# A change to a kernel

A Trainium2 kernel in raw Bass. Each change is traced through the code before it is run; then its result is given, and at the end why.

## The inputs

From the reference program:

~~~python
D_MODEL = 2048
BATCH = 1
SEQ = 256
DEPTH = 2
N_A_LAYERS = DEPTH // 2
N_B_LAYERS = DEPTH - N_A_LAYERS
MLA_HEADS = 16
Q_LORA = 512
KV_LORA = 512
QK_NOPE = 128
QK_ROPE = 64
QK_HEAD = QK_NOPE + QK_ROPE
V_HEAD = 128
MLA_WIDTH = MLA_HEADS * V_HEAD
A_IN_COLS = Q_LORA + KV_LORA + QK_ROPE + MLA_WIDTH
ROPE_THETA = 10000.0
Q_BLOCK = 128
DIL_GROUPS = ((128, 1), (512, 4), (2048, 16))
N_GROUPS = 3
DIL_HEADS = 16
DIL_HEAD_DIM = 128
DIL_WIDTH = DIL_HEADS * DIL_HEAD_DIM
B_Q_COLS = N_GROUPS * DIL_WIDTH
B_IN_COLS = B_Q_COLS + DIL_WIDTH
KV_SHARED_COLS = 2 * N_GROUPS * DIL_WIDTH
LOOKBACK = 128
BAND_BLK = 128
ALIBI_MAX = 8.0
EPS = 1e-6
NEG_INF = -1e30
kernel_name = "yoco_mla_dilated_alibi_hybrid"
_drawn_inputs = setup_inputs
def setup_inputs(seed: int = 0) -> dict:
    key = jax.random.key(seed)
    ks = jax.random.split(key, 20)
    f32 = jnp.float32
    def w(k, shape, fan_in):
        return jax.random.normal(k, shape, f32) * (fan_in ** -0.5)
    def gain(k, shape):
        return 1.0 + 0.02 * jax.random.normal(k, shape, f32)
    nA, nB = N_A_LAYERS, N_B_LAYERS
    return {
        "x": jax.random.normal(ks[0], (BATCH, SEQ, D_MODEL), f32),
        "a_ln": gain(ks[1], (nA, D_MODEL)),
        "a_w_in": w(ks[2], (nA, D_MODEL, A_IN_COLS), D_MODEL),
        "a_ln_q": gain(ks[3], (nA, Q_LORA)),
        "a_w_q_up": w(ks[4], (nA, Q_LORA, MLA_HEADS * QK_HEAD), Q_LORA),
        "a_ln_kv": gain(ks[5], (nA, KV_LORA)),
        "a_w_kv_up": w(ks[6], (nA, KV_LORA, MLA_HEADS * (QK_NOPE + V_HEAD)), KV_LORA),
        "a_q_norm": gain(ks[7], (nA, QK_HEAD)),
        "a_k_norm": gain(ks[8], (nA, QK_HEAD)),
        "a_w_o": w(ks[9], (nA, MLA_WIDTH, D_MODEL), MLA_WIDTH),
        "kv_ln": gain(ks[10], (D_MODEL,)),
        "kv_w": w(ks[11], (D_MODEL, KV_SHARED_COLS), D_MODEL),
        "kv_k_norm": gain(ks[12], (N_GROUPS, DIL_HEAD_DIM)),
        "b_ln": gain(ks[13], (nB, D_MODEL)),
        "b_w_in": w(ks[14], (nB, D_MODEL, B_IN_COLS), D_MODEL),
        "b_q_norm": gain(ks[15], (nB, N_GROUPS, DIL_HEAD_DIM)),
        "b_w_o": w(ks[16], (nB, DIL_WIDTH, D_MODEL), DIL_WIDTH),
    }
def setup_inputs(seed=0):
    import zlib
    import numpy as np
    out = dict(_drawn_inputs(seed))
    spreads = {}
    factors = {'a_ln': 8.0,
     'a_ln_q': 8.0,
     'a_ln_kv': 8.0,
     'a_q_norm': 8.0,
     'a_k_norm': 8.0,
     'kv_ln': 8.0,
     'kv_k_norm': 8.0,
     'b_ln': 8.0,
     'b_q_norm': 8.0}
    for name, (base, spread) in spreads.items():
        noise = np.random.default_rng([zlib.crc32(name.encode()), seed]).standard_normal(out[name].shape)
        drawn = base * np.exp(spread * noise) if base else spread * noise
        out[name] = __import__('jax').numpy.asarray(drawn.astype(out[name].dtype))
    for name, factor in factors.items():
        out[name] = (out[name] * factor).astype(out[name].dtype)
    return out
~~~

## The kernel

This version passes the check below. Parts that the changes do not touch are left out, as marked.

~~~python
from contextlib import ExitStack
import numpy as np
import concourse.bass as bass
from concourse import mybir
F32 = mybir.dt.float32
F32R = mybir.dt.float32r
ALU = mybir.AluOpType
# ... lines 8 to 13 stand in the diff
TILES = SEQ // P
HEADS = 16
PAIRS = HEADS // 2
LORA = 512
LC = LORA // P
ROPE = 64
HALF = ROPE // 2
QK = P + ROPE
GROUPS = 3
EPS = 1e-6
NEG = -1e30
# ... lines 25 to 31 stand in the diff
OUT_STEPS = 32
IN_STEPS = 2 * 8 + 1
MLA_0 = IN_STEPS
OUT_A_0 = MLA_0 + MLA_STEPS * PAIRS
B_0 = OUT_A_0 + OUT_STEPS
# ... lines 37 to 43 left out
OUT_FILLS = 4
OUT_ORDER = [(j, q) for j in (0, 1) for q in range(7)] + [(0, 7), (1, 7)] + [(j, q) for j in (2, 3) for q in range(8)]
OUT_FILL_END = [max(k for k, (j, _) in enumerate(OUT_ORDER) if j == fill) for fill in range(OUT_FILLS)]
Q01, K01, K2V0, V12, Q2GATE = range(5)
# ... lines 48 to 53 stand in the diff
def mla_round(i, k):
    return i * 6 - 1 + k
# ... lines 56 to 64 left out
    return i * 10 + (B_ROUND_0 - 5) + k
def b_units(s):
# ... lines 67 to 73 stand in the diff
               ("k_group", GROUPS), ("q_group", GROUPS), ("q_rope", ROPE), ("k_rope", ROPE)):
    GAIN_COLS[_n] = (_at, _at + _w)
# ... lines 76 to 79 left out
for _n, _w in (("causal", SEQ), ("cos", TILES * HALF), ("sin", TILES * HALF), ("ropes", 8 * TILES * HALF),
               ("rot_a", TILES * 2 * ROPE), ("rot_b", TILES * 2 * ROPE),
               ("k_pe", TILES * ROPE)):
    CONST_COLS[_n] = (_at, _at + _w)
    _at += _w
# ... lines 85 to 91 stand in the diff
            return ctx.enter_context(nc.sbuf_tensor(name, shape, dt))
        def sem(name):
            return ctx.enter_context(nc.semaphore(name))
        def split_pair(name, shape):
# ... lines 96 to 98 left out
        res = sb("res", [P, KC, SEQ])
        xa = split_pair("xa", [P, KC, SEQ])
        xb = split_pair("xb", [P, KC, SEQ])
        lat = tuple(x[:, 0:2 * LC].rearrange("p (w c) k -> p w c k", w=2) for x in xb)
        oT = split_pair("oT", [P, KC, SEQ])
        ident = sb("ident", [P, P])
# ... lines 105 to 111 left out
        v = sb("v", [P, TILES * 6 * P])
        gate = sb("gate", [P, 2, TILES, 2 * P])
        rows = sb("rows", [P, 2, TILES, 512])
        prob = sb("prob", [P, 2, 512])
# ... lines 116 to 122 stand in the diff
        ms = sb("ms", [P, 8])
        rms = sb("rms", [P, 8])
# ... lines 125 to 130 stand in the diff
        top = sb("top", [P, UNITS])
        top_neg = sb("top_neg", [P, UNITS])
        den = sb("den", [P, UNITS])
        den_inv = sb("den_inv", [P, UNITS])
        acc = ctx.enter_context(nc.psum_tensor("acc", [P, 2, TILES, 512], F32))
        score = ctx.enter_context(nc.psum_tensor("score", [P, 512], F32))
        turn = ctx.enter_context(nc.psum_tensor("turn", [P, 512], F32))
        pv_bank = ctx.enter_context(nc.psum_tensor("pv_bank", [P, 512], F32))
# ... lines 139 to 145 stand in the diff
        def gn(name):
            a, b = GAIN_COLS[name]
            return gain[:, a:b]
# ... lines 149 to 151 left out
        sin = cst("sin").rearrange("p (t d) -> p t d", t=TILES)
# ... lines 153 to 170 stand in the diff
        x_split = sem("x_split")
# ... lines 172 to 180 left out
        tok_sums = sem("tok_sums")
# ... lines 182 to 187 left out
        x_hi = sem("x_hi")
        o_hi = sem("o_hi")
        slot_used = sem("slot_used")
        set_up = sem("set_up")
# ... lines 192 to 199 stand in the diff
        r_half_ready = sem("r_half_ready")
        h_half = sem("h_half")
        h_ready = sem("h_ready")
# ... lines 203 to 229 left out
        og_turned = sem("og_turned")
        o_ready = sem("o_ready")
        mask_begun = sem("mask_begun")
        store_begun = sem("store_begun")
        alibi_ready = sem("alibi_ready")
        stored = sem("stored")
# ... lines 236 to 241 left out
        def _(sp):
            def load_x(m):
                sp.dma_start(x_two(m), xT[:, 2 * m:2 * m + 2]).then_inc(x_loaded[m], 16)
            def load(n, static_n, src, width):
                s = static_n % RING
                if static_n >= RING:
                    sp.wait_ge(lo_ready, step_count(n, static_n) - (RING - 1))
                sp.dma_start(raw[:, s, 0:width], src).then_inc(raw_full[s], 16)
            load_x(0)
            sp.dma_start(gain[:], gains).then_inc(gains_loaded, 16)
            load_x(1)
            for n in range(1, 2 * 8):
# ... lines 254 to 256 left out
                if n == 7:
                    sp.dma_start(ident[:], identity).then_inc(loaded, 16)
                    sp.dma_start(phase[:, 0:N_MLA_CONSTS], consts).then_inc(loaded, 16)
                if 7 <= n < 7 + 2 * TILES:
                    sp.dma_start(tok_parts[n - 7], x_tok[n - 7]).then_inc(tok_loaded[n - 7], 16)
# ... lines 262 to 268 stand in the diff
                for k in range(4):
                    load((i, MLA_STEPS), MLA_0 + 2 + k, w_gate[i, k], STEP)
                for k in range(2):
                    load((i, MLA_STEPS), MLA_0 + 6 + k, w_q[i, k], Q_STEP)
# ... lines 273 to 275 left out
            with sp.Fori(0, PAIRS) as i:
                for s in range(B_STEPS):
                    load((i, B_STEPS), B_0 + s, w_b[i, s], STEP)
            with sp.Fori(0, OUT_STEPS // 8) as j:
# ... lines 280 to 294 stand in the diff
            pool.wait_ge(set_up, SET_UPS)
            def stream_rms(g):
                pool.wait_ge(x_mean, g + 1)
                nc.gpsimd.tensor_tensor(r[:], x_ms[:], mhalf[:, 0:TILES], ALU.pow).then_inc(r_ready, 1)
# ... lines 299 to 312 left out
            pool.sem_inc(alibi_ready, 1)
# ... lines 314 to 330 left out
        def _(act):
            def highs(n, static_n, width=STEP, count=2):
                for k in range(count):
# ... lines 334 to 336 left out
                    if sn >= RING:
                        act.wait_ge(slot_used, step_count(m, sn) - (RING - 1))
# ... lines 339 to 342 left out
                    nc.scalar.activation(w[0][:, s, 0:width], raw[:, s, 0:width], ACT.Copy).then_inc(hi_ready, 1)
            def token_squares(m):
                act.wait_ge(tok_loaded[m], 16)
# ... lines 346 to 354 stand in the diff
            def chain_squares(c, buf, steps, pair, width):
                act.wait_ge(slot_used, steps)
                nc.scalar.activation(rows[:, buf, :, 0:width], acc[:, pair, :, 0:width], ACT.Square)\
# ... lines 358 to 365 left out
            def latent_highs(c, k):
                ln = gn("ln_kv" if c == 0 else "ln_q")
# ... lines 368 to 372 left out
            def unit_exp(U, u, width):
                act.wait_ge(top_ready, U + 1)
                nc.scalar.activation(prob[:, u % 2, 0:width], prob[:, u % 2, 0:width], ACT.Exp,
                                     bias=top_neg[:, u:u + 1], accum_out=den[:, u:u + 1])\
                    .then_inc(prob_ready, 1)
            def unit_turned(rnd, u, width):
                turned(rnd, probT[:, 0:width], width)
# ... lines 380 to 387 stand in the diff
                act.wait_ge(x_loaded[m], 16)
                for c in (2 * m, 2 * m + 1):
                    last = nc.scalar.activation(xa[0][:, c], x_chunk(c), ACT.Copy, scale=gn("a_ln")[:, c:c + 1])
                last.then_inc(x_split, 1)
            act.wait_ge(set_up, SET_UPS)
            nc.scalar.activation(half[:], half[:], ACT.Copy).then_inc(tables_loaded, 1)
            act.wait_ge(gains_loaded, 16)
            act.wait_ge(x_loaded[0], 16)
            nc.scalar.activation(xa[0][:, 0], x_chunk(0), ACT.Copy, scale=gn("a_ln")[:, 0:1]).then_inc(first_x_hi, 1)
            act.wait_ge(first_full, 16)
            nc.scalar.activation(w[0][:, 0, 0:STEP // 2], raw[:, 0, 0:STEP // 2], ACT.Copy).then_inc(first_hi, 1)
            nc.scalar.activation(xa[0][:, 1], x_chunk(1), ACT.Copy, scale=gn("a_ln")[:, 1:2]).then_inc(x_split, 1)
            act.wait_ge(raw_full[0], 16)
            nc.scalar.activation(w[0][:, 0, STEP // 2:STEP], raw[:, 0, STEP // 2:STEP], ACT.Copy).then_inc(hi_ready, 1)
# ... lines 402 to 404 left out
            for n in range(IN_STEPS):
# ... lines 406 to 417 left out
                if n == 16:
                    act.wait_ge(slot_used, IN_STEPS)
                    nc.scalar.activation(pe_T, acc[0:ROPE, 0, 0, 0:SEQ], ACT.Copy).then_inc(pe_T_ready, 1)
# ... lines 421 to 424 left out
            for t in range(TILES):
                last = nc.scalar.activation(k_pe[:, t], score[:, t * ROPE:(t + 1) * ROPE], ACT.Copy,
                                            scale=r[:, t:t + 1])
            last.then_inc(pe_ready, 1)
            for t in range(TILES):
                last = nc.scalar.activation(pe_sq[:, t], score[:, t * ROPE:(t + 1) * ROPE], ACT.Square,
                                            scale=r[:, t:t + 1], accum_out=pe_ss[:, t:t + 1])
            last.then_inc(pe_squares, 1)
            def gate_tanhs(steps, par, pair, col=0):
                act.wait_ge(slot_used, steps)
                for t in range(TILES):
                    last = nc.scalar.activation(gate[:, par, t], acc[:, pair, t, col:col + 2 * P], ACT.Tanh,
                                                scale=r_half[:, t:t + 1])
# ... lines 438 to 485 left out
            for k in range(OUT_STEPS):
                if k == 2:
                    mla_queries_turned(1, mla_round(PAIRS, 0))
                mla_attend(PAIRS, k, 2)
# ... lines 490 to 499 stand in the diff
            def b_attend(i, s):
                if s == 1:
                    turned(b_round(i, 0), qT[:, 1024:1536], 512, q_gain[:, 2:3])
                for stage, u in b_units(s):
                    U = (i - 1) * UNITS + (B_UNIT_0 + u)
                    if stage == 3:
                        unit_store(U, i - 1, u)
                    if stage == 1:
                        unit_turned(b_round(i, 1 + u), u, 512)
                    if stage == 0:
                        unit_exp(U, u, 512)
            def b_pair(i, par, attend):
# ... lines 512 to 519 stand in the diff
                        b_attend(i, s)
# ... lines 521 to 541 left out
                    if s == 15:
                        n, pair = b_fill(i, par, V12)
                        act.wait_ge(slot_used, n)
# ... lines 545 to 563 left out
        def _(dve):
            def lows(n, static_n, width=STEP):
                s = static_n % RING
# ... lines 567 to 586 stand in the diff
                dve.wait_ge(lat_hi, 2 * c + k + 1)
                for m in range(2):
                    last = nc.vector.scalar_tensor_tensor(
                        out=lat[1][:, c, 2 * k + m], in0=latent_bank(c, k)[:, m * SEQ:(m + 1) * SEQ],
                        scalar=ln[:, 2 * k + m:2 * k + m + 1], in1=lat[0][:, c, 2 * k + m].bitcast(F32),
                        op0=ALU.mult, op1=ALU.subtract)
# ... lines 593 to 607 stand in the diff
                nc.vector.tensor_tensor(tok_sum[:].rearrange("p (t h) -> p t h", h=1), parts[:, :, 0:1],
                                        parts[:, :, 1:2], ALU.add).then_inc(tok_sums, 1)
                dve.wait_ge(tok_sums, 1)
# ... lines 611 to 623 stand in the diff
                nc.vector.tensor_reduce(ss[:, 0, 0:n].rearrange("p (t u) -> p t u", t=TILES),
                                        rows[:, buf, :, 0:units * span].rearrange("p t (u d) -> p t u d", u=units),
                                        AX_X, ALU.add).then_inc(sums, 1)
                dve.wait_ge(sums, c + 1)
                dve.wait_ge(x_scaled, g + 1)
                nc.vector.scalar_tensor_tensor(
# ... lines 630 to 632 left out
                    op0=ALU.mult, op1=ALU.add).then_inc(means, 1)
# ... lines 634 to 642 left out
            def unit_mask(U, u, bias, width, iteration=None):
# ... lines 644 to 646 left out
                dve.sem_inc(mask_begun, 1)
                nc.vector.tensor_tensor_reduce(out=prob[:, u % 2, 0:width], in0=score[:, 0:width], in1=bias,
                                               scale=1.0, scalar=-3e38, op0=ALU.add, op1=ALU.max,
                                               accum_out=top[:, u:u + 1]).then_inc(mask_done, 1)
# ... lines 651 to 656 left out
            def unit_out(U, u, g, gates_so_far):
# ... lines 658 to 660 left out
                if u >= 2:
                    dve.wait_ge(og_turned, U - 1)
                dve.wait_ge(pv_ready, U + 1)
                nc.vector.scalar_tensor_tensor(out=og[:, u % 2], in0=pv, scalar=den_inv[:, u:u + 1], in1=g,
                                               op0=ALU.mult, op1=ALU.mult).then_inc(og_ready, 1)
            def gates(k, dst, pair, col=0):
                dve.wait_ge(gate_tanh, k + 1)
                nc.vector.scalar_tensor_tensor(out=dst, in0=dst, scalar=1.0, in1=acc[:, pair, :, col:col + 256],
                                               op0=ALU.add, op1=ALU.mult).then_inc(gate_step, 1)
# ... lines 670 to 712 left out
            def rotate(which, src, dst, units, step):
                def table(m):
                    return ropes[:, which, m].rearrange("p (t u d) -> p t u d", t=TILES, u=1).broadcast_to([P, TILES, units, HALF])
                lo, hi = src[:, :, :, 0:HALF], src[:, :, :, HALF:ROPE]
# ... lines 717 to 825 left out
            with dve.Fori(0, (PAIRS - 2) // 2) as t:
# ... lines 827 to 844 stand in the diff
                    mla_query_rows(PAIRS - 1, 1)
                    lows(OUT_A_0 + 3, OUT_A_0 + 3)
                    mla_query_rotate(PAIRS - 1)
# ... lines 848 to 859 stand in the diff
                    b_rows(i - 1, par_before, 3)
                for stage, u in b_units(s):
                    U = (i - 1) * UNITS + (B_UNIT_0 + u)
                    if stage == 3:
                        unit_low(U, i - 1, u)
                    if stage == 2:
                        unit_out(U, u, gate[:, 0, u % 2, (u // 2) * P:(u // 2 + 1) * P], i + PAIRS)
                    if stage == 1:
                        unit_den(U, u)
# ... lines 869 to 877 left out
                    .then_inc(rows_ready, 1)
# ... lines 879 to 887 stand in the diff
                        b_attend(i, s, 1 - par)
                    for k, (_, at, units) in enumerate(B_CHAINS):
                        if s == at:
# ... lines 891 to 893 left out
                    if s == 15:
                        dve.wait_ge(slot_used, i * B_STEPS + (B_0 + 32))
                        nc.vector.tensor_scalar(v[:, 768 + 256:2 * 768], acc[:, (B_FILL_0 + par + V12) % 2, 1], r[:, 1:2],
                                                None, ALU.mult).then_inc(v_dve, 1)
# ... lines 898 to 913 left out
        def _(pe):
# ... lines 915 to 917 left out
            def three(out, x, y, start, stop, **more):
                for k, (a, b) in enumerate(((0, 0), (0, 1), (1, 0))):
                    last = nc.tensor.matmul(out, x(a), y(b), start=start and k == 0, stop=stop and k == 2, **more)
                return last
            def project(n, static_n, count, pair, x, chunk_0, chunks, width, start, stop):
                for m in range(count):
                    slot = use_step(n + m if isinstance(n, int) else n, static_n + m)
                    for k in range(chunks):
                        first, final = m == 0 and k == 0, m == count - 1 and k == chunks - 1
                        for t in range(TILES):
                            last = three(acc[:, pair, t, 0:width],
                                         lambda a: x[a][:, chunk_0 + m * chunks + k, t * P:(t + 1) * P],
# ... lines 930 to 942 stand in the diff
                for src, col in blocks:
                    last = nc.tensor.transpose(turn[:, col:col + P], src, ident[:])
# ... lines 945 to 956 left out
            def unit_turn_out(U, u):
                pe.wait_ge(og_ready, U + 1)
                if u:
                    pe.wait_ge(o_ready, U)
                nc.tensor.transpose(ogT, og[:, u % 2], ident[:]).then_inc(og_turned, 1)
            pe.wait_ge(set_up, SET_UPS)
# ... lines 963 to 986 left out
            pe.wait_ge(x_ready, 1)
# ... lines 988 to 1026 left out
            def mla_score(U, par, u):
# ... lines 1028 to 1032 left out
                at = h * SEQ + t * P
# ... lines 1034 to 1089 left out
            def out_projection(step_0, fill_0, before, h_0, units, attend):
                for at, (j, q) in enumerate(OUT_ORDER):
                    n = fill_0 + j
                    if q == 0:
                        if j >= 2:
                            pe.wait_ge(h_ready, h_0 + j - 1)
                        else:
                            for signal, value in before[j]:
                                pe.wait_ge(signal, value)
                    m = step_0 + at
# ... lines 1100 to 1118 stand in the diff
                h, t = u // 2, u % 2
                if u:
                    pe.wait_ge(mask_done, U)
                for g, (a, b) in enumerate(((0, 256), (256, 384), (384, 512))):
# ... lines 1123 to 1151 left out
            def accumulator_read(i, f, later_pair):
                rows = i * 4 + B_CHAIN_0
# ... lines 1154 to 1156 left out
                elif f == K01 and later_pair:
                    pe.wait_ge(rows_ready, rows)
                    pe.wait_ge(gate_step, i + PAIRS)
                elif f in (Q01, K01):
                    pe.wait_ge(h_ready, 3 + f)
                elif f == K2V0:
                    pe.wait_ge(rows_ready, rows + 1)
                elif f == V12:
                    pe.wait_ge(rows_ready, rows + 2)
                else:
                    pe.wait_ge(rows_ready, rows + 3)
                    pe.wait_ge(v_act, i * 2 + (PAIRS + 1))
            def b_pair(i, par, attend):
                for s in range(B_QUARTERS):
                    f, q = s // 4, s % 4
# ... lines 1172 to 1184 stand in the diff
                        b_turn(i, 0, b_round(i, s - 2), 2 * (s - 7))
                    if s in (9, 10):
# ... lines 1187 to 1204 left out
def constants():
    own_order = np.arange(SEQ, dtype=np.float64)
    causal = np.where(own_order[P:, None] >= own_order[None, :], 0.0, NEG)
    inv = np.float32(10000.0) ** (-np.arange(HALF, dtype=np.float32) / np.float32(HALF))
    ang = (own_order.reshape(TILES, P).astype(np.float32)[:, :, None] * inv[None, None, :]).astype(np.float32)
    tok = token_order().astype(np.float64)
    at = tok.reshape(TILES, P)
    ident = np.eye(P)
    gap = at[:, :, None] - tok[None, None, :]
    parts = [np.where((gap >= 0) & (gap <= P), gap, 1e33)]
    for dil in (4, 16):
        own = np.stack([gap[t][:, t * P:(t + 1) * P] for t in range(TILES)])
        parts.append(np.where((own >= 0) & (own % dil == 0) & (own // dil <= P), own, 1e33))
    gaps = np.concatenate(parts, axis=2)
    slopes = (np.float32(2.0) ** (-np.float32(8.0) * np.arange(1, 3, dtype=np.float32) / np.float32(HEADS)))
    alibi = -slopes.astype(np.float64)[:, None, None, None] * gaps[None]
    cols = [causal, np.cos(ang).transpose(1, 0, 2).reshape(P, -1), np.sin(ang).transpose(1, 0, 2).reshape(P, -1)]
    return {"identity": ident.astype(np.float32), "consts": np.concatenate(cols, axis=1).astype(np.float32),
            "alibis": alibi.transpose(2, 0, 1, 3).reshape(P, -1).astype(np.float32)}
def kernel(**inputs):
# ... lines 1225 to 1227 left out
    xT = a["x"][0].T.reshape(KC, P, SEQ).transpose(1, 0, 2)
    w_a = a["a_w_in"][0]
    lat, pe_cols, gate_cols = w_a[:, 0:2 * LORA], w_a[:, 2 * LORA:2 * LORA + ROPE], w_a[:, 2 * LORA + ROPE:]
    w_in = np.concatenate([slots(lat[:, LORA:], 2), slots(lat[:, 0:LORA], 2)])
    w_pe = slots(pe_cols, KC)[0]
    kv_up = a["a_w_kv_up"][0].reshape(LORA, PAIRS, 2, 2, P).transpose(0, 1, 3, 2, 4)
    w_kv = np.stack([slots(kv_up[:, i].reshape(LORA, 512), 2) for i in range(PAIRS)])
    w_gate = np.stack([slots(gate_cols[:, i * 256:(i + 1) * 256], 4) for i in range(PAIRS)])
    q_up = a["a_w_q_up"][0].reshape(LORA, PAIRS, 2 * QK)
    w_q = np.stack([slots(q_up[:, i], 2) for i in range(PAIRS)])
    def out_slots(w):
        fills = [slots(w[:, 512 * j:512 * j + 512], 2) for j in range(OUT_FILLS)]
        return np.stack([fills[j][q] for j, q in OUT_ORDER]).reshape(OUT_STEPS // 8, 8, P, STEP)
# ... lines 1241 to 1252 left out
    w_b = np.stack(pairs)
    def col(x, n):
        return x.reshape(n, P).T
    gains = np.concatenate([
        col(a["a_ln"][0], KC), col(a["kv_ln"], KC), col(a["b_ln"][0], KC), col(a["a_ln_q"][0], LC),
# ... lines 1258 to 1272 stand in the diff
~~~

## The check

Each version is built for the chip and then run in the instruction-level simulator with its race detector on. The run must end, and the outputs must be finite and agree with the reference within bounds. A version can fail by a data race, a semaphore race, a deadlock, NaN or inf, wrong values, a read of memory that it has not written, or a refusal by the build. The simulator fills memory that was never written with NaN and refuses most reads of bytes that still belong to an earlier tile.

## Change 1, to the kernel above

~~~diff
--- before.py
+++ after.py
@@ -8,6 +8,7 @@
 ACT = mybir.ActivationFunctionType
 AX_X = mybir.AxisListType.X
 P = 128
+HP = P // 2
 SEQ = 256
 D = 2048
 KC = D // P
@@ -25,7 +26,7 @@
 RING = 4
 WARM = 3
 STEP = 2 * 512
-SET_UPS = 3 + 2
+SET_UPS = 2 + 2
 MLA_STEPS = 8
 Q_STEP = 2 * 384
 B_STEPS = 40
@@ -48,6 +49,9 @@
 B_CHAINS = [(Q01, 3, 4), (K01, 7, 4), (K2V0, 11, 2), (Q2GATE, 19, 2)]
 MLA_CHAIN_0 = 2
 B_CHAIN_0 = MLA_CHAIN_0 + 2 * PAIRS
+HALF_FILLS = 2 * OUT_FILLS
+H_SQUARES_AT = (16, 18, 25)
+H_TURNED_AT = (17, 19, 20, 22, 26, 28)
 UNITS = 4
 B_UNIT_0 = UNITS * PAIRS
 B_ROUND_0 = 4 + 6 * PAIRS
@@ -67,7 +71,7 @@
     return [(stage, s - 2 - stage) for stage in (3, 2, 1, 0) if 0 <= s - 2 - stage < UNITS]
 B_LAST_SLOTS = [0, 1, 3, 5, 7, 9, 10, 11, 12]
 def token_order():
-    return np.arange(SEQ).reshape(P, TILES).T.reshape(-1)
+    return np.arange(SEQ).reshape(HP, 2, TILES).transpose(2, 1, 0).reshape(-1)
 GAIN_COLS = {}
 _at = 0
 for _n, _w in (("a_ln", KC), ("kv_ln", KC), ("b_ln", KC), ("ln_q", LC), ("ln_kv", LC), ("q_nope", 1), ("k_nope", 1),
@@ -85,7 +89,7 @@
 N_MLA_CONSTS = CONST_COLS["sin"][1]
 N_PHASE = 2 * TILES * 512
 assert _at <= N_PHASE
-def build_program(nc, xT, x_tok, identity, consts, alibis, gains, w_in, w_pe, w_kv, w_gate, w_q, w_out_a, w_b, w_out_b, outT):
+def build_program(nc, xT, x_later, x_tok, identity, consts, alibis, gains, w_in, w_pe, w_kv, w_gate, w_q, w_out_a, w_b, w_out_b, out_tok):
     ctx = ExitStack()
     with ctx:
         def sb(name, shape, dt=F32):
@@ -116,7 +120,6 @@
         probT = sb("probT", [P, 512])
         q_ropes = (qT[:, 2 * 512:3 * 512], v[:, 2 * 512:3 * 512])
         og = sb("og", [P, 2, P])
-        ones = sb("ones", [P, 1])
         half = sb("half", [P, 1])
         mhalf = sb("mhalf", [P, 8])
         ss = sb("ss", [P, 2, 8])
@@ -125,6 +128,7 @@
         x_ms = sb("x_ms", [P, TILES])
         x_eps = sb("x_eps", [P, TILES])
         tok_ss = sb("tok_ss", [P, 2 * TILES])
+        h_ss = sb("h_ss", [P, TILES, OUT_FILLS])
         tok_sum = sb("tok_sum", [P, TILES])
         r = sb("r", [P, TILES])
         r_half = sb("r_half", [P, TILES])
@@ -139,7 +143,7 @@
         og_bank = ctx.enter_context(nc.psum_tensor("og_bank", [P, 512], F32))
         pv = pv_bank[:, 0:P]
         ogT = og_bank[:, 0:P]
-        x_sum = [bank[:, P:P + 1] for bank in (pv_bank, og_bank)]
+        h_banks = (pv_bank, og_bank, score)
         def cst(name):
             a, b = CONST_COLS[name]
             return phase[:, a:b]
@@ -153,18 +157,19 @@
         ropes = cst("ropes").rearrange("p (w m k) -> p w m k", w=2, m=4)
         rot_a, rot_b = (cst(n).rearrange("p (t u d) -> p t u d", t=TILES, u=2) for n in ("rot_a", "rot_b"))
         k_pe = cst("k_pe").rearrange("p (t d) -> p t d", t=TILES)
-        def even_odd(x):
-            return x.rearrange("p c (m t) -> p c t m", t=TILES)
-        def squares_of(j):
-            return rows[:, j % 2].rearrange("p t (a k) -> p (t a) k", a=2)
+        def later_order(head_columns, tile):
+            return head_columns.rearrange("p a (t h x j) -> p (a t) h x j", t=TILES, h=2, x=TILES)[:, :, :, tile]
+        def of_tile(natural):
+            return natural.rearrange("p (j h t) -> p t h j", h=2, t=TILES)
         x_parts = [kT[:, 0:4 * SEQ], qT[:, 0:4 * SEQ], v[:, 0:4 * SEQ], rows[:, 1].rearrange("p t k -> p (t k)")]
         tok_parts = [res[:, 4 * m:4 * m + 4].rearrange("p c k -> p (c k)") for m in range(2 * TILES)]
         def x_chunk(c):
             return x_parts[c // 4][:, (c % 4) * SEQ:(c % 4 + 1) * SEQ]
         def x_two(m):
             return x_parts[m // 2][:, (m % 2) * 2 * SEQ:(m % 2 + 1) * 2 * SEQ].rearrange("p (c k) -> p c k", c=2)
-        def reduced(j):
-            return prob[:, j // 2, (j % 2) * SEQ:(j % 2 + 1) * SEQ]
+        h = res[:].rearrange("p c k -> p (c k)").rearrange("p (t d) -> p t d", t=TILES)
+        def h_turned_to(m):
+            return h_banks[m % 3][:].rearrange("p (c k) -> p c k", c=2)
         pe_T = og[0:ROPE].rearrange("p a k -> p (a k)")
         x_loaded = [sem(f"x_loaded{m}") for m in range(KC // 2)]
         res_loaded = sem("res_loaded")
@@ -192,8 +197,8 @@
         x_ready = sem("x_ready")
         xb_ready = sem("xb_ready")
         x_squares = sem("x_squares")
-        x_reduced = sem("x_reduced")
-        x_sums = sem("x_sums")
+        h_turned = sem("h_turned")
+        first_tile = sem("first_tile")
         x_mean = sem("x_mean")
         x_scaled = sem("x_scaled")
         r_ready = sem("r_ready")
@@ -262,7 +267,7 @@
             load(16, 16, w_pe, KC * ROPE)
             for m in range(2 * TILES):
                 sp.wait_ge(tok_squares, m + 1)
-                sp.dma_start(res[:, 4 * m:4 * m + 4], xT[:, 4 * m:4 * m + 4]).then_inc(res_loaded, 16)
+                sp.dma_start(tok_parts[m], x_later[m]).then_inc(res_loaded, 16)
             with sp.Fori(0, PAIRS) as i:
                 for k in range(2):
                     load((i, MLA_STEPS), MLA_0 + k, w_kv[i, k], STEP)
@@ -280,15 +285,13 @@
                 for q in range(8):
                     load((j, 8), OUT_B_0 + q, w_out_b[j, q], STEP)
             for j in range(OUT_FILLS):
-                sp.wait_ge(h_half, OUT_FILLS + j + 1)
-                sp.dma_start(outT[:, 4 * j:4 * j + 2], res[:, 4 * j:4 * j + 2]).then_inc(stored, 16)
-                sp.wait_ge(h_ready, OUT_FILLS + j + 1)
-                sp.dma_start(outT[:, 4 * j + 2:4 * j + 4], res[:, 4 * j + 2:4 * j + 4]).then_inc(stored, 16)
+                for t, signal in enumerate((h_half, h_ready)):
+                    sp.wait_ge(signal, OUT_FILLS + j + 1)
+                    sp.dma_start(out_tok[:, t, 512 * j:512 * j + 512], h[:, t, 512 * j:512 * j + 512]).then_inc(stored, 16)
             sp.wait_ge(stored, 32 * OUT_FILLS)
         @block.gpsimd
         def _(pool):
             nc.gpsimd.memset(mhalf[:], -0.5).then_inc(set_up, 1)
-            nc.gpsimd.memset(ones[:], 1.0).then_inc(set_up, 1)
             nc.gpsimd.memset(half[:], 0.5).then_inc(set_up, 1)
             for q_rope in q_ropes:
                 nc.gpsimd.memset(q_rope, 0.0).then_inc(set_up, 1)
@@ -346,9 +349,17 @@
                 nc.scalar.activation(tok_parts[m], tok_parts[m], ACT.Square, accum_out=tok_ss[:, m:m + 1])\
                     .then_inc(tok_squares, 1)
             def stream_squares(j):
-                if j >= 2:
-                    act.wait_ge(x_reduced, j - 1)
-                nc.scalar.activation(squares_of(j), res[:, 4 * j:4 * j + 4], ACT.Square).then_inc(x_squares, 1)
+                act.wait_ge(h_ready, j + 1)
+                for t in range(TILES):
+                    last = nc.scalar.activation(rows[:, j % 2, t], h[:, t, 512 * j:512 * j + 512], ACT.Square,
+                                                accum_out=h_ss[:, t, j:j + 1])
+                last.then_inc(x_squares, 1)
+            def stream_highs(dst, ln, m):
+                act.wait_ge(h_turned, m + 1)
+                for c in range(2):
+                    last = nc.scalar.activation(dst[0][:, 2 * m + c], h_turned_to(m)[:, c], ACT.Copy,
+                                                scale=gn(ln)[:, 2 * m + c:2 * m + c + 1])
+                last.then_inc(x_hi, 1)
             def half_r(g):
                 act.wait_ge(r_ready, g + 1)
                 nc.scalar.activation(r_half[:], r[:], ACT.Copy, scale=0.5).then_inc(r_half_ready, 1)
@@ -380,8 +391,8 @@
             def unit_store(U, i, u):
                 act.wait_ge(og_turned, U + 1)
                 act.sem_inc(store_begun, 1)
-                nc.scalar.activation(oT[0][:, bass.ds(i * 2 + u // 2, 1), (u % 2) * P:(u % 2 + 1) * P].rearrange(
-                    "p a k -> p (a k)"), ogT, ACT.Copy).then_inc(o_hi, 1)
+                nc.scalar.activation(later_order(oT[0][:, bass.ds(i * 2 + u // 2, 1)], u % 2), of_tile(ogT), ACT.Copy)\
+                    .then_inc(o_hi, 1)
             act.dma_start(raw[:, 0, 0:STEP // 2], w_in[0, :, 0:STEP // 2]).then_inc(first_full, 16)
             act.dma_start(raw[:, 0, STEP // 2:STEP], w_in[0, :, STEP // 2:STEP]).then_inc(raw_full[0], 16)
             def x_highs(m):
@@ -490,10 +501,11 @@
                 if k == 10:
                     act.wait_ge(mask_done, UNITS * PAIRS)
                     act.dma_start(phase[:], alibis).then_inc(loaded, 16)
-                if k in (16, 17, 24):
-                    j = (16, 17, 24).index(k)
-                    act.wait_ge(h_ready, j + 1)
-                    stream_squares(j)
+                if k in H_SQUARES_AT:
+                    stream_squares(H_SQUARES_AT.index(k))
+                if k - 1 in H_TURNED_AT:
+                    stream_highs(xb, "b_ln", H_TURNED_AT.index(k - 1))
+                    stream_highs(xa, "kv_ln", H_TURNED_AT.index(k - 1))
                 highs(OUT_A_0 + 4 + k, OUT_A_0 + 4 + k, count=1)
             def b_fill(i, par, f):
                 return i * B_STEPS + (B_0 + 8 * (f + 1)), (B_FILL_0 + par + f) % 2
@@ -512,8 +524,10 @@
                 for s in range(B_QUARTERS):
                     highs((i, B_STEPS), B_0 + 4 + 2 * s, count=1)
                     if not attend and s == 0:
-                        act.wait_ge(h_ready, OUT_FILLS)
-                        stream_squares(3)
+                        stream_squares(OUT_FILLS - 1)
+                    if not attend and s in (1, 2):
+                        for m in range(HALF_FILLS - 2, HALF_FILLS):
+                            stream_highs((xb, xa)[s - 1], ("b_ln", "kv_ln")[s - 1], m)
                     if not attend and s == 3:
                         half_r(1)
                     if attend:
@@ -567,20 +581,13 @@
                 dve.wait_ge(hi_ready, step_count(n, static_n) + 1)
                 nc.vector.tensor_tensor(w[1][:, s, 0:width], raw[:, s, 0:width], w[0][:, s, 0:width].bitcast(F32),
                                         ALU.subtract).then_inc(lo_ready, 1)
-            def scaled_stream(dst, ln, j, k, view=lambda x: x):
-                at = slice(4 * j, 4 * j + 4)
-                src = view(res[:, at])
-                hi, lo = (d[:, at] if src.shape[2] == SEQ else d[:, at].rearrange("p c (t m) -> p c t m", t=TILES)
-                          for d in dst)
-                g = gn(ln)[:, at]
-                g_all = g.rearrange("p (c k) -> p c k", k=1) if src.shape[2] == SEQ \
-                    else g.rearrange("p (c k m) -> p c k m", k=1, m=1)
-                nc.vector.tensor_tensor(hi, src, g_all.broadcast_to(src.shape), ALU.mult).then_inc(x_hi, 1)
-                dve.wait_ge(x_hi, k + 1)
-                for c in range(4):
-                    last = nc.vector.scalar_tensor_tensor(out=lo[:, c], in0=src[:, c], scalar=g[:, c:c + 1],
-                                                          in1=hi[:, c].bitcast(F32), op0=ALU.mult,
-                                                          op1=ALU.subtract)
+            def stream_lows(dst, ln, m, highs_so_far):
+                dve.wait_ge(x_hi, highs_so_far)
+                for c in range(2):
+                    at = 2 * m + c
+                    last = nc.vector.scalar_tensor_tensor(
+                        out=dst[1][:, at], in0=h_turned_to(m)[:, c], scalar=gn(ln)[:, at:at + 1],
+                        in1=dst[0][:, at].bitcast(F32), op0=ALU.mult, op1=ALU.subtract)
                 return last
             def latent_lows(c, k):
                 ln = gn("ln_kv" if c == 0 else "ln_q")
@@ -593,15 +600,8 @@
                 last.then_inc(turn_read, 1)
             def unit_low(U, i, u):
                 dve.wait_ge(o_hi, U + 1)
-                at = (bass.ds(i * 2 + u // 2, 1), slice((u % 2) * P, (u % 2 + 1) * P))
-                nc.vector.tensor_tensor(oT[1][:, at[0], at[1]].rearrange("p a k -> p (a k)"), ogT,
-                                        oT[0][:, at[0], at[1]].rearrange("p a k -> p (a k)").bitcast(F32),
-                                        ALU.subtract).then_inc(o_ready, 1)
-            def stream_reduce(j):
-                dve.wait_ge(x_squares, j + 1)
-                out = reduced(j).rearrange("p (t m) -> p t m", t=TILES)
-                src = squares_of(j).rearrange("p c (m t) -> p t m c", t=TILES)
-                nc.vector.tensor_reduce(out, src, AX_X, ALU.add).then_inc(x_reduced, 1)
+                hi, lo = (later_order(x[:, bass.ds(i * 2 + u // 2, 1)], u % 2) for x in oT)
+                nc.vector.tensor_tensor(lo, of_tile(ogT), hi.bitcast(F32), ALU.subtract).then_inc(o_ready, 1)
             def token_mean():
                 dve.wait_ge(tok_squares, 2 * TILES)
                 parts = tok_ss[:].rearrange("p (t h) -> p t h", h=2)
@@ -611,13 +611,11 @@
                 nc.vector.tensor_scalar(x_ms[:], tok_sum[:], 1.0 / D, EPS, ALU.mult, ALU.add).then_inc(x_mean, 1)
                 nc.vector.tensor_scalar(x_eps[:], tok_sum[:], EPS / D, EPS * EPS, ALU.mult, ALU.add).then_inc(x_scaled, 1)
             def stream_mean():
-                dve.wait_ge(x_sums, 1)
-                for t in range(TILES):
-                    last = nc.vector.tensor_scalar(x_ms[:, t:t + 1], x_sum[t], 1.0 / D, EPS, ALU.mult, ALU.add)
-                last.then_inc(x_mean, 1)
-                for t in range(TILES):
-                    last = nc.vector.tensor_scalar(x_eps[:, t:t + 1], x_sum[t], EPS / D, EPS * EPS, ALU.mult, ALU.add)
-                last.then_inc(x_scaled, 1)
+                dve.wait_ge(x_squares, OUT_FILLS)
+                nc.vector.tensor_reduce(tok_sum[:], h_ss[:], AX_X, ALU.add).then_inc(tok_sums, 1)
+                dve.wait_ge(tok_sums, 2)
+                nc.vector.tensor_scalar(x_ms[:], tok_sum[:], 1.0 / D, EPS, ALU.mult, ALU.add).then_inc(x_mean, 1)
+                nc.vector.tensor_scalar(x_eps[:], tok_sum[:], EPS / D, EPS * EPS, ALU.mult, ALU.add).then_inc(x_scaled, 1)
             def chain_sums(c, buf, units, span, g):
                 dve.wait_ge(squares, c + 1)
                 n = TILES * units
@@ -827,18 +825,16 @@
                 mla_pair(t * 2 + 2, 0, 2)
                 mla_pair(t * 2 + 3, 1, 2)
             def add_stream(j, step_0, fill_0, h_0):
-                dve.wait_ge(slot_used, step_0 + OUT_FILL_END[j] + 1)
                 if not h_0 and j == 0:
                     dve.wait_ge(res_loaded, 16 * 2 * TILES)
-                for a in range(2):
-                    at = res[:, 4 * j + 2 * a:4 * j + 2 * a + 2]
-                    add = acc[:, (fill_0 + j) % 2, a]
-                    if h_0:
-                        at, add = even_odd(at), add.rearrange("p (b t m) -> p b t m", b=2, t=TILES)
+                for t in range(TILES):
+                    if h_0 and j == OUT_FILLS - 1 and not t:
+                        dve.wait_ge(first_tile, 1)
                     else:
-                        add = add.rearrange("p (b k) -> p b k", b=2)
-                    nc.vector.tensor_tensor(at, add, at, ALU.add).then_inc((h_half, h_ready)[a], 1)
-                dve.wait_ge(h_ready, h_0 + j + 1)
+                        dve.wait_ge(slot_used, step_0 + OUT_FILL_END[j] + 1)
+                    at = h[:, t, 512 * j:512 * j + 512]
+                    nc.vector.tensor_tensor(at, acc[:, (fill_0 + j) % 2, t], at, ALU.add)\
+                        .then_inc((h_half, h_ready)[t], 1)
             for k in range(OUT_STEPS):
                 mla_attend(PAIRS, 0, k, 2)
                 if k == 0:
@@ -848,12 +844,10 @@
                 if k in OUT_FILL_END:
                     j = OUT_FILL_END.index(k)
                     add_stream(j, OUT_A_0, OUT_A_FILL_0, 0)
-                    scaled_stream(xb, "b_ln", j, (0, 1, 4, 6)[j], even_odd).then_inc(xb_ready, 1)
-                if k in (20, 21, 27):
-                    stream_reduce((20, 21, 27).index(k))
-                if k in (18, 19, 25):
-                    j = (18, 19, 25).index(k)
-                    scaled_stream(xa, "kv_ln", j, (2, 3, 5)[j], even_odd).then_inc(x_ready, 1)
+                if k - 1 in H_TURNED_AT:
+                    m = H_TURNED_AT.index(k - 1)
+                    stream_lows(xb, "b_ln", m, 2 * m + 1).then_inc(xb_ready, 1)
+                    stream_lows(xa, "kv_ln", m, 2 * m + 2).then_inc(x_ready, 1)
                 lows(OUT_A_0 + 4 + k, OUT_A_0 + 4 + k)
             def b_attend(i, s, par_before):
                 if s == 0:
@@ -879,9 +873,10 @@
             def b_pair(i, par, attend):
                 for s in range(B_QUARTERS):
                     lows((i, B_STEPS), B_0 + 4 + 2 * s)
-                    if not attend and s == 0:
-                        scaled_stream(xa, "kv_ln", OUT_FILLS - 1, 7, even_odd).then_inc(x_ready, 1)
-                        stream_reduce(OUT_FILLS - 1)
+                    if not attend and s in (1, 2):
+                        for m in range(HALF_FILLS - 2, HALF_FILLS):
+                            stream_lows((xb, xa)[s - 1], ("b_ln", "kv_ln")[s - 1], m, m + (7, 9)[s - 1])\
+                                .then_inc((xb_ready, x_ready)[s - 1], 1)
                     if not attend and s == 2:
                         stream_mean()
                     if attend:
@@ -930,13 +925,15 @@
                                          lambda b: w[b][:, slot, k * width:(k + 1) * width],
                                          start and first, stop and final)
                     last.then_inc(slot_used, 1)
-            def stream_sums():
-                for j in range(4):
-                    pe.wait_ge(x_reduced, j + 1)
+            def stream_turned(m):
+                pe.wait_ge(h_ready, m // 2 + 1)
+                if m >= 3:
+                    pe.wait_ge(x_ready, KC // 2 + m - 2)
+                for c in range(2):
                     for t in range(TILES):
-                        last = nc.tensor.matmul(x_sum[t], reduced(j)[:, t * P:(t + 1) * P], ones[:],
-                                                start=j == 0, stop=j == 3)
-                last.then_inc(x_sums, 1)
+                        last = nc.tensor.transpose(h_turned_to(m)[:, c, t * P:(t + 1) * P],
+                                                   h[:, t, (2 * m + c) * P:(2 * m + c + 1) * P], ident[:])
+                last.then_inc(h_turned, 1)
             def turn_rows(rnd, blocks):
                 if not isinstance(rnd, int) or rnd:
                     pe.wait_ge(turn_read, rnd)
@@ -1100,19 +1097,20 @@
                     s = use_step(m, m)
                     if j == 0:
                         pe.wait_ge(o_ready, units + 2 * 2 * (q + 1))
-                    for k in range(2):
-                        for o in range(4):
-                            last = three(acc[:, n % 2, o // 2, (o % 2) * SEQ:(o % 2 + 1) * SEQ],
-                                         lambda a: w[a][:, s, k * 512 + o * P:k * 512 + (o + 1) * P],
-                                         lambda b: oT[b][:, 2 * q + k],
-                                         q == 0 and k == 0 and o % 2 == 0, q == 7 and k == 1,
-                                         skip_group_check=True)
+                    final = h_0 and at == OUT_STEPS - 1
+                    for k, t in ((0, 0), (1, 0), (0, 1), (1, 1)) if final else ((0, 0), (0, 1), (1, 0), (1, 1)):
+                        last = three(acc[:, n % 2, t], lambda a: oT[a][:, 2 * q + k, t * P:(t + 1) * P],
+                                     lambda b: w[b][:, s, k * 512:(k + 1) * 512], q == 0 and k == 0, q == 7 and k == 1)
+                        if final and (k, t) == (1, 0):
+                            last.then_inc(first_tile, 1)
                     last.then_inc(slot_used, 1)
                     attend(at)
             def mla_last(at):
                 if at == 2:
                     mla_queries_turned(PAIRS, 0, mla_round(PAIRS, 0))
                 mla_attend(PAIRS, 0, at, 2)
+                if at in H_TURNED_AT:
+                    stream_turned(H_TURNED_AT.index(at))
             out_projection(OUT_A_0, OUT_A_FILL_0, [[(gate_step, PAIRS)], [(rows_ready, B_CHAIN_0)]], 0, 0, mla_last)
             B_X = {Q01: xb, K01: xa, K2V0: xa, V12: xa, Q2GATE: xb}
             def b_score(U, u):
@@ -1172,13 +1170,14 @@
                     if q == 0:
                         accumulator_read(i, f, attend)
                     if not attend and f == Q01:
-                        pe.wait_ge(xb_ready, q + 1)
+                        pe.wait_ge(xb_ready, 2 * (q + 1))
                     if not attend and f == K01:
-                        pe.wait_ge(x_ready, KC // 2 + q + 1)
+                        pe.wait_ge(x_ready, KC // 2 + 2 * (q + 1))
                     project((i, B_STEPS), B_0 + 2 * s, 2, (B_FILL_0 + par + f) % 2, B_X[f], 4 * q, 2, 512,
                             q == 0, q == 3)
-                    if not attend and s == 1:
-                        stream_sums()
+                    if not attend and s == 0:
+                        for m in range(HALF_FILLS - 2, HALF_FILLS):
+                            stream_turned(m)
                     if attend:
                         b_attend(i, s)
                     if s in (7, 8):
@@ -1258,15 +1257,18 @@
         col(a["a_ln_kv"][0], LC), col(a["a_q_norm"][0][0:P], 1), col(a["a_k_norm"][0][0:P], 1),
         col(a["kv_k_norm"], GROUPS), col(a["b_q_norm"][0], GROUPS),
         np.broadcast_to(a["a_q_norm"][0][P:], (P, ROPE)), np.broadcast_to(a["a_k_norm"][0][P:], (P, ROPE))], axis=1)
-    x_tok = a["x"][0].reshape(TILES, P, 2, D // 2).transpose(0, 2, 1, 3).reshape(2 * TILES, P, D // 2)
-    arrays = {"xT": xT, "x_tok": x_tok, **constants(), "gains": gains, "w_in": w_in, "w_pe": w_pe, "w_kv": w_kv,
+    x_tok, x_later = (x.reshape(TILES, P, 2, D // 2).transpose(0, 2, 1, 3).reshape(2 * TILES, P, D // 2)
+                      for x in (a["x"][0], a["x"][0][token_order()]))
+    arrays = {"xT": xT, "x_later": x_later, "x_tok": x_tok, **constants(), "gains": gains, "w_in": w_in, "w_pe": w_pe, "w_kv": w_kv,
               "w_gate": w_gate, "w_q": w_q, "w_out_a": out_slots(a["a_w_o"][0]), "w_b": w_b,
               "w_out_b": out_slots(a["b_w_o"][0])}
     arrays = {f"in_{k}": np.ascontiguousarray(x) for k, x in arrays.items()}
     nc = bacc.Bacc("TRN2", target_bir_lowering=False, num_devices=1)
     args = [nc.dram_tensor(k, x.shape, mybir.dt.from_np(x.dtype), kind="ExternalInput").ap()
             for k, x in arrays.items()]
-    args.append(nc.dram_tensor("out_T", (P, KC, SEQ), F32, kind="ExternalOutput").ap())
+    args.append(nc.dram_tensor("out_tok", (P, TILES, D), F32, kind="ExternalOutput").ap())
     build_program(nc, *args)
-    got = run_bass_kernel_spmd(nc, [arrays], core_ids=[0]).results[0]["out_T"]
-    return np.ascontiguousarray(np.asarray(got).transpose(1, 0, 2).reshape(D, SEQ).T)[None]
+    got = run_bass_kernel_spmd(nc, [arrays], core_ids=[0]).results[0]["out_tok"]
+    out = np.empty((SEQ, D), np.float32)
+    out[token_order()] = np.asarray(got).transpose(1, 0, 2).reshape(SEQ, D)
+    return out[None]
~~~

### Trace

1. Hunks, in order:
   - `HP`, `SET_UPS` 5→4, `H_SQUARES_AT`, `H_TURNED_AT`: schedules. `ones` and its memset go.
   - `token_order()`: new permutation of 256 tokens, also used for the alibi table, `x_later` and the output.
   - `h_ss` [P,2,4] is added. `h_banks` is `pv_bank`, `og_bank`, `score`. `h` is a token-major view of `res`.
   - Semaphores `h_turned` and `first_tile` replace `x_reduced` and `x_sums`.
   - SP: `res` is loaded from `x_later`; the stores go to `out_tok`.
   - ACT: `stream_squares` accumulates into `h_ss`; `stream_highs` writes `xb[0]`/`xa[0]`; `unit_store` permutes into `oT[0]`.
   - DVE: `stream_lows`, `unit_low`, `stream_mean`, and `add_stream` by token tile.
   - PE: `stream_turned`; out projection with `oT` stationary; waits on `xb_ready`/`x_ready` doubled.
   - Host: inputs and the output reorder.

2. Set-ups. The remaining gpsimd memsets are `mhalf`, `half` and two `q_rope`, which is 2+2 = 4, equal to `SET_UPS`. Both `ones` and its only use (`stream_sums`) are gone. Closed.

3. Order of `h`. `reshape(64,2,2).transpose(2,1,0)` puts token 4j+2h+t at position 128t+64h+j; call this pi. Position 0 is token 0, position 1 token 4, position 4 token 16, position 64 token 2, position 128 token 1. `x_later` is `x[token_order()]`, split into `TILES` by halves of D. The load `tok_parts[m]` puts half m%2 of tile m//2 at elements 1024m of `res`, so `h[:, t, d]` is tile t, feature d. `res_loaded` reaches 64, as `16 * 2 * TILES` asks. Each load waits for `tok_squares >= m + 1` before overwriting its part.

4. MLA output. Tile x of the natural queries has column n = 4j'+2h+t. `of_tile` views it as (t,h,j'), and `later_order` writes position 128t+64h+32x+j'. Token 128x+n is 4(32x+j')+2h+t, whose place is exactly that. Out projection A multiplies `oT[a][:, 2*q+k, t*P:(t+1)*P]` into `acc[:, n % 2, t]`, partitions being later positions of tile t. That matches `h[:, t, ...]`. Correct for A.

5. Fill ends. `OUT_ORDER` gives fill ends 14, 15, 23, 31. Transposes at 17 and 19 (m=0,1) need `h_ready` 1; 20 and 22 need 2; 26 and 28 need 3. All of those fills finish earlier on PE, and DVE adds at k=14, 15, 23. Do the transposes overwrite live `pv_bank`, `og_bank` or `score`? At position 14, j=0 and q=7, PE waits `o_ready >= 32`, so all 32 MLA units have been scored, multiplied and turned out before position 17. Closed by `pe.wait_ge(o_ready, units + 2 * 2 * (q + 1))`.

6. Bank reuse. m=3 waits `x_ready >= 8+1`, met after the lows of m=0. m=6 waits 12 (m=3 done) and m=7 waits 13 (m=4 done). The lows follow the highs through `x_hi`, so both readers are finished. `x_hi` counts: m=0 gives 1, 2; m=5 gives 11, 12; then xb 6, 7 are 13, 14 (`m + 7`) and xa 6, 7 are 15, 16 (`m + 9`), in ACT's order. The counts agree.

7. Cycle in B pair 0? PE issues both transposes after s=0. ACT makes xb highs at s=1 and xa highs at s=2, with DVE lows at the same s. PE needs `xb_ready` 8 at s=3 and `x_ready` 16 at s=7. At s=1 it needs only 4, already given by m=0..3. No cycle here.

8. Same-bank readers. After the xb highs of m, DVE may read `h_turned_to(m)` while ACT reads the same bank for the xa highs. The Trainium skill's PSUM page says ACT and DVE reads of one bank × quadrant collide in hardware. `stream_lows(xb, "b_ln", m, 2 * m + 1)` waits only for the first of the two highs, so overlap is possible on the timeline. Whether the check counts read against read does not follow from the printed code. This stays a possible, timing-dependent hazard, not a certain one.

9. Mean. `stream_mean` waits `x_squares` 4; ACT increments at 16, 18, 25 and at B s=0. The reduction of [P,2,4] gives [P,2]; `tok_sums` goes 1 to 2. `h_ss[:, t, j:j+1]` is written for all eight cells before the wait passes. Closed.

10. Last fill. With `final`, the order (0,0),(1,0),(0,1),(1,1) completes tile 0 first, and `first_tile` is attached to its last matmul. DVE then reads `acc[..., 0]` while PE writes `acc[..., 1]`; each is 512 fp32, a separate 2 KiB bank. The second add waits `slot_used`. SP stores tile 0 on `h_half` and tile 1 on `h_ready`, eight stores of 16 = 128 = `32 * OUT_FILLS`. Closed.

11. B output. `b_attend` calls `unit_store(U, i - 1, u)` and DVE calls `unit_low(U, i - 1, u)`: the same two functions as just traced for MLA. In which order are B's queries? `stream_turned` transposes `h[:, t, ...]` into columns t*P.., so `xa`/`xb` columns are in order pi. `project` puts tile t in `acc[:, pair, t]`, and the alibi table uses `tok = token_order()` for rows and columns. So unit u's rows are later positions of tile u%2, and column n of `ogT` is position 128x+n, token pi(128x+n).

12. Where should they land? Out projection B reads `oT` columns t*P..(t+1)*P into `acc[..., t]`, and `add_stream` now adds that straight to `h[:, t, ...]`. Position s must therefore go to column s. The removed lines did that with `(u % 2) * P:(u % 2 + 1) * P`.

13. By hand, unit u=0, x=0. n=1 is (j'=0,h=0,t=1): it goes to column 128, which is token 1, but it is the result for token 4. n=4 (j'=1) goes to column 1, which is token 4, but carries the result of position 4, token 16. n=127 (j'=31,h=1,t=1) goes to 128+64+31 = 223, token 4·31+2+1 = 127, while it belongs to position 127, token 4·63+2 = 254. Unit u=1, n=0 goes to column 32, token 128, but belongs to token 1.

14. Could something undo this? A column c receives the result of token pi(pi(c)), where pi(c) is needed. pi(pi(1)) = 16 against pi(1) = 4, so it does not cancel. The residual in `h` stays in order pi, and the host applies `out[token_order()]` once. A host permutation could not repair a sum of two differently ordered terms. `unit_low` uses the same views, so the high and low parts agree with each other and both are misplaced.

15. Size of the error. The B inputs carry gains multiplied by 8 (`kv_ln`, `b_ln`), and `v` has no head norm printed, so the attention term is large. Adding another token's term changes nearly every row. Values remain finite, and every `oT` column is still written: the map is a bijection over the two tiles.

16. Weighing. Certain on every schedule: layer B's attention outputs enter the wrong tokens' residual rows. Possible only: the ACT/DVE same-bank read overlap of step 8, which could be met earlier if counted. Counts, rings and setup close. The forecast is a run that ends with finite but wrong output.

Verdict before the run: it gives wrong values (chance of passing: 4 in 100).

### Result

The version failed with a data race.

~~~text
PsumBankConflict: PSUM bank conflict (core 0): DVE READ(pv_bank) and the earlier Activation READ(pv_bank) both use PSUM bank 6, partitions 0-31, and nothing orders them: the earlier instruction is Activation instruction #328 and engine DVE is only synchronized with Activation instructions through #326.
Prior Instruction I-1379 : ACT Activation out=[dt.float32r@xa_hi_set+256:[[4096, 128], [1, 256]]] in=[dt.float32@pv_bank_set+256:[[512, 128], [1, 256]], 0, dt.float32@gain_set+17:[[192, 128], [1, 1]], 0] func=ActivationFunctionType.Copy  update:S[x_hi]++1
Current Instruction I-3334 : DVE TensorScalarPtr wait:S[x_hi]>=1 out=[dt.float32r@xb_lo_set:[[4096, 128], [1, 256]]] in=[dt.float32@pv_bank_set:[[512, 128], [1, 256]], dt.float32@gain_set+32:[[192, 128], [1, 1]], dt.float32@xb_hi_set:[[4096, 128], [1, 256]]] op0=AluOpType.mult reverse0=False op1=AluOpType.subtract reverse1=False apply_transpose=False is_tensor_scalar_addr=False is_scalar_tensor_tensor=True is_tensor_tensor_scan=False negate_second_output=False 
~~~

## Trying a fix

Step 8: I-3334 is the m=0 `xb` low, passing on `x_hi` 1, against I-1379, Activation #328, the `xa` high on `pv_bank`, bank 6. Its twin is `m + (7, 9)[s - 1]`. Steps 11 to 14 give the second fault, mended too.

~~~diff
--- before.py
+++ after.py
@@ -162,4 +162,8 @@
         def of_tile(natural):
             return natural.rearrange("p (j h t) -> p t h j", h=2, t=TILES)
+        def unit_columns(x, i, u, in_order):
+            if in_order:
+                return x[:, bass.ds(i * 2 + u // 2, 1), (u % 2) * P:(u % 2 + 1) * P].rearrange("p a k -> p (a k)")
+            return later_order(x[:, bass.ds(i * 2 + u // 2, 1)], u % 2)
         x_parts = [kT[:, 0:4 * SEQ], qT[:, 0:4 * SEQ], v[:, 0:4 * SEQ], rows[:, 1].rearrange("p t k -> p (t k)")]
         tok_parts = [res[:, 4 * m:4 * m + 4].rearrange("p c k -> p (c k)") for m in range(2 * TILES)]
@@ -389,8 +393,8 @@
             def unit_turned(rnd, u, width):
                 turned(rnd, probT[:, 0:width], width)
-            def unit_store(U, i, u):
+            def unit_store(U, i, u, in_order=False):
                 act.wait_ge(og_turned, U + 1)
                 act.sem_inc(store_begun, 1)
-                nc.scalar.activation(later_order(oT[0][:, bass.ds(i * 2 + u // 2, 1)], u % 2), of_tile(ogT), ACT.Copy)\
+                nc.scalar.activation(unit_columns(oT[0], i, u, in_order), ogT if in_order else of_tile(ogT), ACT.Copy)\
                     .then_inc(o_hi, 1)
             act.dma_start(raw[:, 0, 0:STEP // 2], w_in[0, :, 0:STEP // 2]).then_inc(first_full, 16)
@@ -516,5 +520,5 @@
                     U = (i - 1) * UNITS + (B_UNIT_0 + u)
                     if stage == 3:
-                        unit_store(U, i - 1, u)
+                        unit_store(U, i - 1, u, True)
                     if stage == 1:
                         unit_turned(b_round(i, 1 + u), u, 512)
@@ -599,8 +603,8 @@
                         op0=ALU.mult, op1=ALU.subtract)
                 last.then_inc(turn_read, 1)
-            def unit_low(U, i, u):
+            def unit_low(U, i, u, in_order=False):
                 dve.wait_ge(o_hi, U + 1)
-                hi, lo = (later_order(x[:, bass.ds(i * 2 + u // 2, 1)], u % 2) for x in oT)
-                nc.vector.tensor_tensor(lo, of_tile(ogT), hi.bitcast(F32), ALU.subtract).then_inc(o_ready, 1)
+                hi, lo = (unit_columns(x, i, u, in_order) for x in oT)
+                nc.vector.tensor_tensor(lo, ogT if in_order else of_tile(ogT), hi.bitcast(F32), ALU.subtract).then_inc(o_ready, 1)
             def token_mean():
                 dve.wait_ge(tok_squares, 2 * TILES)
@@ -847,5 +851,5 @@
                 if k - 1 in H_TURNED_AT:
                     m = H_TURNED_AT.index(k - 1)
-                    stream_lows(xb, "b_ln", m, 2 * m + 1).then_inc(xb_ready, 1)
+                    stream_lows(xb, "b_ln", m, 2 * m + 2).then_inc(xb_ready, 1)
                     stream_lows(xa, "kv_ln", m, 2 * m + 2).then_inc(x_ready, 1)
                 lows(OUT_A_0 + 4 + k, OUT_A_0 + 4 + k)
@@ -856,5 +860,5 @@
                     U = (i - 1) * UNITS + (B_UNIT_0 + u)
                     if stage == 3:
-                        unit_low(U, i - 1, u)
+                        unit_low(U, i - 1, u, True)
                     if stage == 2:
                         unit_out(U, u, gate[:, 0, u % 2, (u // 2) * P:(u // 2 + 1) * P], i + PAIRS)
@@ -876,5 +880,5 @@
                     if not attend and s in (1, 2):
                         for m in range(HALF_FILLS - 2, HALF_FILLS):
-                            stream_lows((xb, xa)[s - 1], ("b_ln", "kv_ln")[s - 1], m, m + (7, 9)[s - 1])\
+                            stream_lows((xb, xa)[s - 1], ("b_ln", "kv_ln")[s - 1], m, m + 9)\
                                 .then_inc((xb_ready, x_ready)[s - 1], 1)
                     if not attend and s == 2:
~~~

Each `xb` low now follows both highs of its bank. In B pair 0, DVE at s=1 waits for ACT's s=2 highs; these need PE's step `B_0 + 4`, whose lows and `xb_ready` 6 already exist, so no cycle shows. Layer B now stores position s in column s, while MLA keeps its reordering. The remaining risks are a left-out direct call of the store functions and another fault hidden behind the first message. Chance of passing: 77 in 100.

The patched version passed the check.

The run confirms the bank cure and shows no deadlock in B pair 0; it was not run on a chip. The store-order edits ran only together with the waits, so neither is proven alone. A left-out direct call of `unit_store` or `unit_low` was named as a risk, and the pass speaks against one in layer B. The patch cures by order. It gives up the `xb` lows overlapping ACT's `xa` highs of the same m.

## Why change 1 failed

The deciding rule comes from the message and the Trainium skill's PSUM page: two engines on one bank × quadrant at the same time collide, reads included, whichever columns they read, and the check fails a pair that nothing orders. Before the change, `scaled_stream` made highs and lows on DVE from `res` in SBUF, so no second engine read a PSUM bank there. The chip would be exposed too: the page measures ScalarE-read with VectorE-read raising the collision error and returning wrong data when the streams overlap (this kernel not run on a chip).

The trace in hindsight. Step 8 named the pair and the wait, then stopped at "Whether the check counts read against read does not follow from the printed code". The check's failure list names a data race, under which the simulator reported this unordered pair, and the skill page that the step cited counts reads against reads. Calling it "timing-dependent" assumed that overlap must occur, while the message objects to missing order. Step 16 then ranked it below the layer B fault, although m=0 is turned at position 17 of projection A, before any B unit. Its forecast of a run that ends with finite but wrong output was false: the check failed on the data race.

The permutation fault of steps 11 to 14 recounts correctly, and the patched version mends it by storing layer B's units in position order. That it alone would give wrong values is likely, not run.

To carry over. When two engines access one PSUM bank × quadrant, order every such pair of accesses, reads included and whatever the columns. A wait that counts only up to the value that the second engine needs leaves the first engine's later reads of that bank unordered: either the wait counts past them too, or they wait for the second engine's read.
